# A change to a kernel

A Trainium2 kernel in Tile. Each change is traced through the code before it is run; then its result is given, and at the end why.

## The inputs

From the reference program:

~~~python
D_MODEL = 1024
BATCH = 1
SEQ = 256
DEPTH = 2
GRID_W = 64
CTX_LEN = 256
N_MIXERS = 2
N_ATTN_LAYERS = (DEPTH + 1) // 2
N_HGRN_LAYERS = DEPTH // 2
EPS = 1e-6
HEAD_DIM = 64
N_HEADS = D_MODEL // HEAD_DIM
N_KV_HEADS = 4
GROUP = N_HEADS // N_KV_HEADS
WINDOW = 128
BLOCK = 128
ROPE_THETA = 10000.0
ATTN_IN_W = (N_HEADS + 2 * N_KV_HEADS) * HEAD_DIM
HG_EXPAND = 128
HG_HEADS = D_MODEL // HG_EXPAND
HG_DK = HG_EXPAND
HG_DV = D_MODEL // HG_HEADS
HG_DF = HG_HEADS * HG_DK
HG_CHUNK = 32
HG_SPLITS = [HG_DF, 2 * HG_DF, 3 * HG_DF, 3 * HG_DF + D_MODEL]
HG_IN_W = 3 * HG_DF + 2 * D_MODEL
D_FF = 2816
CONV_W = 3
SWA_HEADS = 8
SWA_KV_HEADS = 2
SWA_HEAD_DIM = 64
SWA_WINDOW = 128
SWA_BLOCK = 128
GLA_HEADS = 4
GLA_DK = D_MODEL // 2 // GLA_HEADS
GLA_DV = D_MODEL // GLA_HEADS
GLA_GATE_RANK = 16
GLA_TAU = 16.0
GLA_CHUNK = 64
SWA_Q_W = SWA_HEADS * SWA_HEAD_DIM
SWA_KV_W = SWA_KV_HEADS * SWA_HEAD_DIM
GLA_K_W = GLA_HEADS * GLA_DK
GLA_V_W = GLA_HEADS * GLA_DV
def setup_inputs(seed=0):
    out = dict(first_inputs(seed))
    for name, value in second_inputs(seed + 1).items():
        if name != "x":
            out[name + "_2"] = value
    return out
def setup_inputs(seed=0):
    import zlib
    import numpy as np
    out = dict(_drawn_inputs(seed))
    spreads = {}
    factors = {'norm1_g': 3.311,
     'attn_q_gain': 8.0,
     'attn_k_gain': 8.0,
     'attn_sink': 8.0,
     'hgrn_o_gain': 4.027,
     'hgrn_lb_logits': 4.58,
     'ffn_conv_b': 7.127,
     'ffn1_norm_2': 4.309,
     'mix_norm_2': 3.1,
     'swa_q_norm_2': 8.0,
     'swa_k_norm_2': 8.0,
     'swa_sinks_2': 58.551,
     'gla_gate_bias_2': 3.032,
     'gla_out_norm_2': 6.448,
     'ffn2_norm_2': 5.189}
    for name, (base, spread) in spreads.items():
        noise = np.random.default_rng([zlib.crc32(name.encode()), seed]).standard_normal(out[name].shape)
        drawn = base * np.exp(spread * noise) if base else spread * noise
        out[name] = __import__('jax').numpy.asarray(drawn.astype(out[name].dtype))
    for name, factor in factors.items():
        out[name] = (out[name] * factor).astype(out[name].dtype)
    return out
~~~

## The kernel

This version passes the check below. Parts that the changes do not touch are left out, as marked.

~~~python
from contextlib import ExitStack
import numpy as np
import concourse.bacc as bacc
import concourse.bass as bass
import concourse.tile as tile
from concourse import mybir
from concourse.bass_utils import run_bass_kernel_spmd
F32 = mybir.dt.float32
F32R = mybir.dt.float32r
BF16 = mybir.dt.bfloat16
I32 = mybir.dt.int32
U8 = mybir.dt.uint8
# ... lines 13 to 15 left out
P = 128
D = 1024
T = 256
FF = 2816
NF = FF // P
EPS = 1e-6
NEG = -float(2 ** 100)
HALF = 1024
MAGIC = float(0x5F3759DF)
PHASES = ("l0", "l1", "s0", "s1")
LOW = [0, 1, 2, 3, 8, 9, 10, 11]
HIGH = [4, 5, 6, 7, 12, 13, 14, 15]
HEAD_COLS = np.concatenate([np.r_[LOW[c] * 64:LOW[c] * 64 + 64, HIGH[c] * 64:HIGH[c] * 64 + 64] for c in range(8)])
SWA_COLS = np.concatenate([np.r_[c * 64:c * 64 + 64, (4 + c) * 64:(4 + c) * 64 + 64] for c in range(4)])
VEC = [("ada_b", 96), ("norm1_g", 16), ("norm2_g", 16), ("conv_w", 132), ("conv_b", 44), ("q_gain", 1), ("k_gain", 1),
       ("o_gain", 1), ("lb", 16), ("ffn1_norm", 16), ("mix_norm", 16), ("ffn2_norm", 16), ("swa_q", 2), ("swa_k", 2),
       ("gla_bias", 8), ("gla_norm", 16), ("sink", 16), ("swa_sink", 16)]
VOFF = {}
NVEC = 0
# ... lines 35 to 41 stand in the diff
    COFF[_n] = NCST
    NCST += _w
WIDE = ("mm", "ax")
NARROW = ("mm",)
LEVELS = [1, 2, 4, 8, 16, 32, 64]
def constants():
    c = np.zeros((P, NCST), np.float32)
    def put(name, a):
        c[:a.shape[0], COFF[name]:COFF[name] + a.shape[1]] = a
    put("ident", np.eye(P, dtype=np.float32))
    pa = np.zeros((P, P), np.float32)
    pr = np.zeros((P, P), np.float32)
    for p in range(P):
        if (p % 32) < 16:
            pa[p + 16, p] = -1.0
        else:
            pa[p - 16, p] = 1.0
        if (p % 64) < 32:
            pr[p + 32, p] = -1.0
        else:
            pr[p - 32, p] = 1.0
    hs = np.zeros((P, 2), np.float32)
    hs[:64, 0] = 1.0
# ... lines 65 to 70 stand in the diff
    put("mlt", np.where(j < i, NEG, 0.0).astype(np.float32))
    put("mle", np.where(j <= i, NEG, 0.0).astype(np.float32))
    t = np.arange(T)
    d = np.arange(P) % 64
    inv = (np.float32(10000.0) ** (-np.arange(16, dtype=np.float32) / np.float32(16))).astype(np.float32)
    pos = np.where((d < 32)[:, None], (t // 64)[None, :], (t % 64)[None, :]).astype(np.float32)
    ang = pos * inv[d % 16][:, None]
    ra = np.concatenate([pa, np.cos(ang), np.sin(ang)], 1).astype(np.float32)
    inv = (np.float32(10000.0) ** (-np.arange(0, 64, 2, dtype=np.float32) / np.float32(64))).astype(np.float32)
    ang = t[None, :].astype(np.float32) * inv[d % 32][:, None]
    rr = np.concatenate([pr, np.cos(ang), np.sin(ang)], 1).astype(np.float32)
    return c, np.stack([ra, rr])
def level_masks():
    m = np.zeros((P, 7, 512), np.float32)
    s = np.arange(P)
    for li, L in enumerate(LEVELS):
        nb = P // (2 * L)
        blk = np.arange(64) // L
# ... lines 89 to 91 left out
    return m.reshape(P, -1)
class Act:
    def __init__(s, b, n, N, name):
        s.N = N
        s.per = 1024 // N
        nt = -(-n // s.per)
        s.h = [b.u4([P, s.per, N], F32R, f"{name}h{i}") for i in range(nt)]
        s.l = [b.u4([P, s.per, N], F32R, f"{name}l{i}") for i in range(nt)]
    def hi(s, k):
        return s.h[k // s.per][:, k % s.per, :]
    def lo(s, k):
        return s.l[k // s.per][:, k % s.per, :]
class Unit:
    pass
class Stream:
    LOOK = 3
    def __init__(s, b, dram):
        s.b, s.dram = b, dram
        s.specs = []
        s.halves = []
        s.raw = None
        s.cur = -1
        s.pos = HALF
# ... lines 115 to 124 stand in the diff
        b.nc.vector.tensor_tensor(out=lo, in0=src, in1=hi.bitcast(F32), op=ALU.subtract)
        s.halves.append((hi, lo))
    def prefetch(s, upto):
        upto = min(upto, 2 * s.dram.shape[0])
        while len(s.halves) < upto:
            s._emit()
    def block(s, spec, n=P):
        if s.pos + n > HALF:
            assert s.pos == HALF
            s.pos = 0
            s.cur += 1
            s.prefetch(s.cur + 1 + s.LOOK)
        hi, lo = s.halves[s.cur]
        r = (hi[:, s.pos:s.pos + n], lo[:, s.pos:s.pos + n])
        s.pos += n
        s.specs.append(spec)
        return r
def cols(i, n=P):
    return slice(i * n, (i + 1) * n)
class Kernel:
    def __init__(s, tc, ctx, a, out, phases=PHASES, taps=None):
        s.tc, s.nc, s.a, s.out, s.phases, s.taps = tc, tc.nc, a, out, phases, taps
        nc = s.nc
        s.cp = ctx.enter_context(tc.tile_pool(name="cp", bufs=1))
        s.wp = ctx.enter_context(tc.tile_pool(name="wp", bufs=2))
        s.up = ctx.enter_context(tc.tile_pool(name="up", bufs=2))
        s.pp = ctx.enter_context(tc.tile_pool(name="pp", bufs=4, space=bass.MemoryType.PSUM))
        s.ws = Stream(s, a["wst"])
        s.uid = 0
        s.mmi = 0
        s.mmseq = WIDE
        s.bg = []
        s.sides = []
    def tick(s, n=1):
        for _ in range(n):
            while s.bg:
                try:
                    next(s.bg[0])
# ... lines 163 to 165 left out
    def side(s, g):
        s.sides.append(g)
    def step(s, n=1):
        for _ in range(n):
            for g in list(s.sides):
                try:
                    next(g)
# ... lines 173 to 180 left out
    def nm(s, x):
        s.uid += 1
        return f"{x}_{s.uid}"
    def raw(s, name):
        return s.wp.tile([P, 2 * HALF], F32, tag="raw", name=name, bufs=2)
    def u4(s, shape, dt=F32, name="u"):
        return s.up.tile(shape, dt, tag="u4", name=s.nm(name), bufs=20)
    def t2(s, shape, dt=F32, name="t"):
        return s.up.tile(shape, dt, tag="t2", name=s.nm(name), bufs=14)
    def sm(s, n, name="s", dt=F32):
        return s.up.tile([P, n], dt, tag="sm", name=s.nm(name), bufs=24)
    def mm(s, name="mm"):
        s.mmi += 1
        tag = s.mmseq[s.mmi % len(s.mmseq)]
        return s.pp.tile([P, 512], F32, tag=tag, name=s.nm(name), bufs=3 if tag == "mm" else 5)
    def ax(s, name="ax"):
        return s.pp.tile([P, 512], F32, tag="ax", name=s.nm(name), bufs=5)
    def c(s, name, a=0, b=None):
        o = COFF[name]
        w = dict(CST)[name]
        return s.cst[:, o + a:o + (w if b is None else b)]
    def v(s, name, i, n=1):
        return s.vec[:, VOFF[name] + i:VOFF[name] + i + n]
    def ap(s, t, off, dims):
        return bass.AP(tensor=t.tensor, offset=t.offset + off, ap=[t.ap[0]] + [list(d) for d in dims])
    def load(s):
        nc = s.nc
        s.cst = s.cp.tile([P, NCST], F32, name="cst")
        s.vec = s.cp.tile([P, NVEC], F32, name="vec")
        s.msk = s.cp.tile([P, 7 * 512], U8, name="msk")
        s.XC = s.cp.tile([P, 8, 512], F32, name="XC")
        s.S = s.cp.tile([P, 8, 32], F32, name="S")
        s.mod = s.cp.tile([P, 2, 48, 2], F32, name="mod")
        s.s1 = s.cp.tile([P, 2, 16, 2], F32, name="s1")
        s.identr = s.cp.tile([P, P], F32R, name="identr")
        s.mskr = s.cp.tile([P, 3, P], F32R, name="mskr")
        s.lbt = s.cp.tile([P, 2, 8], F32, name="lbt")
# ... lines 218 to 227 stand in the diff
        for i, m in enumerate(("mgt", "mlt", "mle")):
            nc.vector.tensor_copy(s.mskr[:, i, :], s.c(m))
    def load_late(s):
        nc = s.nc
        for i in range(7):
            m = s.t2([P, 512], name="mk")
            nc.scalar.dma_start(out=m, in_=s.a["msk"][:, cols(i, 512)])
            nc.gpsimd.tensor_copy(s.msk[:, cols(i, 512)], m)
    def lower_bound(s):
# ... lines 237 to 241 left out
        nc.vector.tensor_tensor(out=e[:, 0:8], in0=l0, in1=mx, op=ALU.subtract)
        nc.vector.tensor_tensor(out=e[:, 8:16], in0=l1, in1=mx, op=ALU.subtract)
        nc.scalar.activation(e, e, AF.Exp)
        r = s.sm(8)
        nc.vector.tensor_tensor(out=r, in0=e[:, 0:8], in1=e[:, 8:16], op=ALU.add)
        nc.vector.reciprocal(r, r)
        p0 = s.sm(8)
        p1 = s.sm(8)
        nc.vector.tensor_tensor(out=p0, in0=e[:, 0:8], in1=r, op=ALU.mult)
        nc.vector.tensor_tensor(out=p1, in0=e[:, 8:16], in1=r, op=ALU.mult)
        nc.vector.tensor_tensor(out=p1, in0=p0, in1=p1, op=ALU.add)
        nc.vector.tensor_tensor(out=s.lbt[:, 0, :], in0=p1, in1=p0, op=ALU.subtract)
# ... lines 254 to 281 stand in the diff
        out = s.mod[:, l, g * 16:(g + 1) * 16, :].rearrange("p (j b) t -> p j b t", b=4)
        in0 = s.ap(pt, 0, [[32, 4], [128, 4], [1, 2]])
# ... lines 284 to 292 stand in the diff
        s.nc.vector.scalar_tensor_tensor(s.s1[:, l, which * 8:which * 8 + 8, :], s.mod[:, l, base:base + 8, :], 1.0,
                                         s.ap(gain, 0, [[1, 8], [0, 2]]), ALU.add, ALU.mult)
    def ada_vec(s, l):
        nc = s.nc
        sb = [s.u4([P, 1024], name="sb") for _ in range(2)]
        for st in range(2):
            nc.sync.dma_start(out=sb[st], in_=s.a["cb"][:, st])
            nc.scalar.activation(sb[st], sb[st], AF.Silu)
        for i in range(24):
            w = s.raw(s.nm("adav"))
            nc.sync.dma_start(out=w, in_=s.a["adat"][i])
            for j in range(2):
                for st in range(2):
                    junk = s.t2([P, 1024], BF16, name="junk")
                    nc.vector.scalar_tensor_tensor(junk, w[:, cols(j, 1024)], 1.0, sb[st], ALU.mult, ALU.mult,
                                                   accum_out=s.mod[:, l, 2 * i + j, st:st + 1])
            yield
        m = s.mod[:, l]
        nc.vector.tensor_tensor(out=m, in0=m, in1=s.ap(s.v("ada_b", l * 48, 48), 0, [[1, 48], [0, 2]]), op=ALU.add)
        s.ada_gain(l, 0)
        s.ada_gain(l, 1)
        yield
    def rsqrt(s, src, n, mul, add):
        nc = s.nc
        a, y, t = s.sm(n), s.sm(n), s.sm(n)
        nc.vector.tensor_scalar(a, src, mul, add, ALU.mult, ALU.add)
        nc.vector.tensor_scalar(y.bitcast(I32), a.bitcast(I32), -0.5, MAGIC, ALU.mult, ALU.add)
        for _ in range(3):
            nc.vector.tensor_tensor(out=t, in0=y, in1=y, op=ALU.mult)
            nc.vector.scalar_tensor_tensor(t, t, -0.5, a, ALU.mult, ALU.mult)
            nc.vector.scalar_tensor_tensor(y, t, 1.5, y, ALU.add, ALU.mult)
        return y
    def xstat(s, m, c0, N):
        nc = s.nc
        x = s.XC[:, m, c0:c0 + N]
        if m == 0:
            s.sqs = s.t2([P, N], name="sqs")
            nc.scalar.activation(s.sqs, x, AF.Square)
        else:
            q = s.t2([P, N], name="sq")
            nc.scalar.activation(q, x, AF.Square)
            nc.vector.tensor_tensor(out=s.sqs, in0=s.sqs, in1=q, op=ALU.add)
    def xgain(s, m, gain):
        nc = s.nc
        x = s.XC[:, m, :T]
        if gain[0] == "shift":
            l = gain[1]
            if m == 0:
                s.xg = Act(s, 8, T + 2, "xg")
                for h, lo in zip(s.xg.h, s.xg.l):
                    i = 3 * s.xg.h.index(h)
                    n = min(3, 8 - i)
                    b = s.mod[:, l, 24 + i:24 + i + n, :]
                    nc.scalar.copy(h[:, 0:n, T:T + 2], b)
                    nc.vector.tensor_tensor(out=lo[:, 0:n, T:T + 2], in0=b, in1=h[:, 0:n, T:T + 2].bitcast(F32), op=ALU.subtract)
            g = s.s1[:, l, 8 + m, 0:1]
        else:
            if m == 0:
                s.xg = Act(s, 8, T, "xg")
            g = s.v(gain[0], gain[1] * 8 + m)
        hi, lo = s.xg.hi(m)[:, 0:T], s.xg.lo(m)[:, 0:T]
        nc.scalar.activation(hi, x, AF.Copy, scale=g)
        nc.vector.scalar_tensor_tensor(lo, x, g, hi.bitcast(F32), ALU.mult, ALU.subtract)
    def xdone(s, m, nxt, st=0):
        if nxt is None:
            return
        if nxt[0] == "mod":
# ... lines 360 to 362 left out
        s.xstat(m, st * T, T)
    def xmod(s, m, st, l, which):
        if m == 0 and st == 0:
            s.xs = [s.u4([P, 2, 512], name="xs") for _ in range(4)]
        s.nc.gpsimd.tensor_scalar(s.xs[m // 2][:, m % 2, cols(st, T)], s.XC[:, m, cols(st, T)],
                                  s.s1[:, l, which * 8 + m, st:st + 1], None, ALU.mult)
    def colsum(s, sqs, N):
        ps = s.ax("ss")
        for t in range(N // P):
            s.nc.tensor.matmul(ps[:, t:t + 1], sqs[:, cols(t)], s.c("one", 0, 1), start=True, stop=True)
        return ps
    def rowbc(s, r, nt, ps):
        for t in range(nt):
            s.nc.tensor.matmul(ps[:, cols(t)], r[:, t:t + 1].to_broadcast([P, P]), s.c("ident"), start=True, stop=True)
    def headbc(s, r, nt, stride, o, ps):
        for t in range(nt):
            for hd in range(2):
                i = t * stride + o + hd
                s.nc.tensor.matmul(ps[64 * hd:64 * hd + 64, cols(t)], r[:, i:i + 1].to_broadcast([P, 64]), s.c("ident"),
                                   start=True, stop=True, tile_position=(0, 64 * hd))
    def norm_mod(s, sqs, l, which, st):
        nc = s.nc
        r = s.rsqrt(s.colsum(sqs, T)[:, 0:2], 2, 1.0 / D, EPS)
        yield
        ps = s.ax("rb")
        s.rowbc(r, 2, ps)
        if st == 0:
            s.h = Act(s, 8, 512, "h")
        sh = 0 if which == 0 else 24
        for k in range(8):
            t = s.t2([P, T], name="nt")
            nc.vector.tensor_tensor(out=t, in0=ps[:, :T], in1=s.xs[k // 2][:, k % 2, cols(st, T)], op=ALU.mult)
            b = s.mod[:, l, sh + k, st:st + 1]
            hi, lo = s.h.hi(k)[:, cols(st, T)], s.h.lo(k)[:, cols(st, T)]
            nc.scalar.activation(hi, t, AF.Identity, bias=b)
            nc.vector.scalar_tensor_tensor(lo, t, b, hi.bitcast(F32), ALU.add, ALU.subtract)
        yield
    def by_stream(s, wb, act, l, gidx, nxt, ns, pre=()):
        for st in range(ns):
            for m in range(8):
                ps = pre[m] if m < len(pre) else s.lin(wb(m), act, T, o=st * T)
                x = s.XC[:, m, cols(st, T)]
                s.nc.vector.scalar_tensor_tensor(x, ps[:, :T], s.mod[:, l, gidx + m, st:st + 1], x, ALU.mult, ALU.add)
                s.xdone(m, nxt, st)
                s.step()
            if nxt is not None and nxt[0] == "mod":
                s.side(s.norm_mod(s.sqs, nxt[1], nxt[2], st))
    def lin_late(s, wb, act, n):
        pss = [s.mm() for _ in range(2)]
        for m, ps in enumerate(pss):
            for k, w in enumerate(wb(m, range(n - 1))):
                s.mm3(ps[:, :T], w, act, k, T, k == 0, False)
        for m, ps in enumerate(pss):
            s.mm3(ps[:, :T], wb(m, [n - 1])[0], act, n - 1, T, False, True)
        return pss
    def lin_streams(s, wbs, act):
        pss = [s.mm() for _ in wbs]
        n = len(wbs[0])
        for ps, wb in zip(pss, wbs):
            for i in range(n):
                s.mm3(ps[:, :T], wb[i], act, i, T, i == 0, i == n - 1)
            s.step()
        s.flush()
        for i in range(n):
# ... lines 427 to 451 stand in the diff
    def norm_second_bc(s, r):
        nc = s.nc
        ps = s.ax("rb")
        s.rowbc(r, 2, ps)
        rb = s.up.tile([P, T], F32, tag="rb", name=s.nm("rb"), bufs=2)
        nc.vector.tensor_copy(rb, ps[:, :T])
        return rb
    def mm3(s, ps, w, act, k, N, first, last, o=0):
        t = s.nc.tensor
        hi, lo = act.hi(k)[:, o:o + N], act.lo(k)[:, o:o + N]
        t.matmul(ps, w[0], hi, start=first, stop=False)
        t.matmul(ps, w[0], lo, start=False, stop=False)
        t.matmul(ps, w[1], hi, start=False, stop=last)
    def mm3t(s, ps, w, act, k, tt, first, last):
        t = s.nc.tensor
        hi, lo = act.hi(k)[:, cols(tt)], act.lo(k)[:, cols(tt)]
        t.matmul(ps, hi, w[0], start=first, stop=False)
        t.matmul(ps, hi, w[1], start=False, stop=False)
        t.matmul(ps, lo, w[0], start=False, stop=last)
    def wblocks(s, name, l, m, ks, rows=None):
        return [s.ws.block((name, l, cols(k) if rows is None else rows[cols(k)], m)) for k in ks]
    def lin(s, wb, act, N, o=0):
        ps = s.mm()
        n = len(wb)
# ... lines 476 to 509 stand in the diff
            for t in range(4):
                nc.tensor.matmul(ss[:, t * 4 + 2 * c:t * 4 + 2 * c + 2], sq[:, cols(t)], s.c("hsel"), start=True, stop=True)
        rk = s.rsqrt(ss[:, 0:16], 16, 1.0 / 64, EPS)
# ... lines 513 to 521 stand in the diff
            nc.vector.tensor_tensor(out=kT[c], in0=rb, in1=kT[c], op=ALU.mult)
            s.rope(kT[c][:, 0:T])
            for hd in range(2):
                r, ro = s.hrow(hd), s.hrow(1 - hd)
                k = kT[c][r, :]
                nc.scalar.copy(kh[hd][r, c, :], k)
                nc.vector.tensor_tensor(out=kl[r, c, :], in0=k, in1=kh[hd][r, c, :].bitcast(F32), op=ALU.subtract)
                nc.vector.tensor_copy(kh[hd][ro, c, :], k)
        kk = kh, kl
        o = Act(s, 8, 512, "o")
        s.mmseq = NARROW
        sink = lambda c: s.v("sink", 2 * c, 2)
        aq = s.attn_q(pq, 512, s.v("q_gain", 0), sink(0), True)
        qq = next(aq)
        px = []
        for c in range(9):
# ... lines 538 to 540 left out
            pv = s.attn_pv0(c - 1, prev, vt, o) if c > 0 else iter(())
            if c == 0:
                next(aq)
            if c < 7:
                ps = s.mm()
                wb = s.wblocks("attn_w_in", 0, qcol(c + 1), range(8))
                for k in range(4):
                    s.mm3(ps, wb[k], h, k, 512, k == 0, False)
            next(sc, None)
            next(pv, None)
            s.tick()
            if c < 7:
                for k in range(4, 8):
                    s.mm3(ps, wb[k], h, k, 512, False, k == 7)
                aq = s.attn_q(ps, 512, s.v("q_gain", 0), sink(c + 1), True)
                qq = next(aq)
            next(pv, None)
            next(sc, None)
            s.tick()
            if c < 7:
                next(aq)
            next(pv, None)
            next(sc, None)
        s.drain()
        s.mmseq = WIDE
        s.by_stream(lambda m: s.wblocks("attn_w_out", 0, cols(m), range(8), HEAD_COLS), o, 0, 16, ("mod", 0, 1), 2)
    def rope_load(s, i):
        s.rt = s.cp.tile([P, 640], F32, tag="rt", name=s.nm("rt"))
        s.nc.scalar.dma_start(out=s.rt, in_=s.a["rope"][i])
    def rope(s, x):
        nc = s.nc
        pr = s.ax("rope")
# ... lines 573 to 576 left out
        nc.vector.tensor_tensor(out=x, in0=t[:, 0, :], in1=t[:, 1, :], op=ALU.add)
    def hrow(s, hd):
        return slice(64 * hd, 64 * hd + 64)
    def attn_q(s, ps, N, gain, sink, parts=False):
        nc = s.nc
        nt = N // P
        sq = s.t2([P, N], name="sqq")
        nc.scalar.activation(sq, ps[:, :N], AF.Square)
        q = s.t2([P, N], name="qg")
        nc.scalar.activation(q, ps[:, :N], AF.Copy, scale=gain)
# ... lines 587 to 589 left out
        ss = s.ax("ssq")
        for t in range(nt):
            nc.tensor.matmul(ss[:, 2 * t:2 * t + 2], sq[:, cols(t)], s.c("hsel"), start=True, stop=True)
        r.scl = s.rsqrt(ss[:, 0:2 * nt], 2 * nt, 1.0, 64 * EPS)
        r.nscl = s.sm(2 * nt)
# ... lines 595 to 598 left out
        if parts:
            r.hl = [s.t2([P, N], F32R, name="qhl") for _ in range(2)]
            for hd in range(2):
                a, b = s.hrow(hd), s.hrow(1 - hd)
                nc.scalar.copy(r.hl[hd][a, :], q[a, :])
                nc.vector.tensor_tensor(out=r.hl[hd][b, :], in0=q[a, :], in1=r.hl[hd][a, :].bitcast(F32), op=ALU.subtract)
        yield
    def softmax(s, pss, t0, nt, W, qq, sink, name):
        nc = s.nc
        scl, nscl, nsink = qq.scl, qq.nscl, qq.nsink
        n = 2 * nt
        mx, nm, es, sm = s.sm(n), s.sm(n), s.sm(n), s.sm(n)
        for hd in range(2):
            nc.vector.tensor_reduce(out=mx[:, hd * nt:(hd + 1) * nt], in_=pss[hd][:, 0:nt * W].rearrange("p (t w) -> p t w", t=nt),
                                    axis=AX.X, op=ALU.max)
        ps = []
# ... lines 615 to 632 left out
    def attn_scores0(s, c, qq, kk, sink, px):
# ... lines 634 to 641 left out
        for t in range(2):
            pss = [s.ax("sc") for _ in range(2)]
# ... lines 644 to 648 left out
        pss = [s.ax("sc") for _ in range(2)]
# ... lines 650 to 654 left out
    def attn_pv0(s, c, pr, vt, o):
# ... lines 656 to 663 left out
                    nc.tensor.transpose(ptx[:, kt * 256 + t * 128:kt * 256 + t * 128 + 128], px[t][hd][:, 0, cols(kt)], s.c("ident"))
# ... lines 665 to 671 left out
                nc.tensor.transpose(ptc[:, cols(t)], px[t][hd][:, 0, cols(2 + kt)], s.c("ident"))
            for t in range(2):
                nc.tensor.transpose(ptc[:, cols(2 + t)], pc[hd][:, t, cols(kt)], s.c("ident"))
# ... lines 675 to 682 left out
        for kt in range(2):
            for hd in range(2):
                nc.tensor.matmul(po[r[hd], :], vt[:, 2 + kt, vc[hd]], tcs[2 * hd + kt], start=kt == 0, stop=False,
                                 tile_position=(0, 64 * hd))
        for kt in range(2):
            for hd in range(2):
                nc.tensor.matmul(po[r[hd], 0:256], vt[:, kt, vc[hd]], tx[hd][:, cols(kt, 256)], start=False, stop=kt == 1,
                                 tile_position=(0, 64 * hd))
        s.split(o.hi(c), o.lo(c), po)
        yield
    def ffn_first(s, l, h, ns, nxt):
        nc = s.nc
        N = T * ns
        up = lambda m: (s.wblocks("ffn_w_up", l, cols(m), range(8)), s.wblocks("ffn_w_up", l, cols(NF + m), range(8)))
        parts = [range(0, 8), range(8, 15), range(15, 22)] if ns == 2 else [range(22)]
        rb = None
        for pi, part in enumerate(parts):
            hid = Act(s, len(part), N, "hid")
            pre = {}
            last = pi == len(parts) - 1
            for i, m in enumerate(part):
# ... lines 704 to 708 left out
                else:
# ... lines 710 to 714 left out
                    if m == 0:
                        rb = s.norm_second_bc(r)
# ... lines 717 to 752 left out
    def hgrn(s, h):
        nc = s.nc
        W = "hgrn_w_in"
        s.mmseq = NARROW
        oT = [s.u4([P, 4, T], name="oT") for _ in range(2)]
        units = [Unit() for _ in range(4)]
        for _ in s.hgrn_proj(units[0], 0, h):
# ... lines 760 to 775 left out
        s.mmseq = WIDE
# ... lines 777 to 794 left out
    def hgrn_proj(s, r, u, h):
        nc = s.nc
        W = "hgrn_w_in"
# ... lines 798 to 803 left out
        wb = lambda d, hh: s.wblocks(W, 0, cols(8 + (1 - d) * 8 + 2 * u + hh), range(8))
# ... lines 805 to 820 left out
        pss = [s.mm() if i < 3 else s.ax() for i in range(4)]
# ... lines 822 to 827 left out
        for i, ps in enumerate(pss):
# ... lines 829 to 840 left out
    def hgrn_act2(s, r, u):
# ... lines 842 to 847 left out
        for t in (r.Gc, r.U):
            for hh in range(2):
                hd = 2 * u + hh
                nc.scalar.activation(t[:, :, hh, :], t[:, :, hh, :], AF.Ln, scale=s.lbt[:, 1, hd:hd + 1],
                                     bias=s.lbt[:, 0, hd:hd + 1])
    def hgrn_levels(s, r, u):
# ... lines 854 to 861 left out
        one = s.c("one", 0, 1).to_broadcast([P, T - 1])
# ... lines 863 to 888 left out
        for i in range(4):
            hh, tt = i // 2, i % 2
# ... lines 891 to 908 left out
    def hgrn_out(s, r, oT):
# ... lines 910 to 936 left out
            nc.tensor.matmul(ss[:, i:i + 1], sq[:, i // 2, cols(i % 2)], s.c("one", 0, 1), start=True, stop=True)
        rs = s.rsqrt(ss[:, 0:4], 4, 1.0 / 128, EPS)
        yield
        rb = s.ax("rbo")
# ... lines 941 to 943 left out
    def level_mm_hgrn(s, E, L, li, Ad):
# ... lines 945 to 947 left out
        for i in range(8):
            d, hh, tt = i // 4, (i // 2) % 2, i % 2
# ... lines 950 to 955 left out
    def ffn_second(s, names, l, nxt):
# ... lines 957 to 959 left out
        rb = None
        st = {}
        def finish(m, pg, pu):
            t = s.t2([P, T], name="gt")
            nc.vector.tensor_tensor(out=t, in0=pg[:, :T], in1=st["rb"], op=ALU.mult)
# ... lines 965 to 977 left out
                nc.vector.tensor_scalar(rh, st["rb"], 0.5, None, ALU.mult)
# ... lines 979 to 986 left out
    def mix(s, l, nxt):
        nc = s.nc
        W = "w_in_2"
# ... lines 990 to 992 left out
        lin = lambda base, m: s.lin(s.wblocks(W, l, cc(base, m), range(8)), h, T)
# ... lines 994 to 1000 left out
        s.mmseq = NARROW
# ... lines 1002 to 1007 left out
        pk = [lin(kb0, 0)]
        r = s.norm_second()
        pk.append(lin(kb0, 1))
        rb = s.norm_second_bc(r)
# ... lines 1012 to 1048 left out
        pv = lin(va0, 0)
# ... lines 1050 to 1055 left out
        for c in range(4):
            pq = s.lin(s.wblocks(W, l, qa0 + SWA_COLS[cols(c)], range(8)), h, T)
# ... lines 1058 to 1062 left out
            if c == 0:
                pt = s.ax("svp")
                for tt in range(2):
                    nc.tensor.transpose(pt[:, cols(tt)], vT[:, cols(tt)], s.c("ident"))
                nc.scalar.copy(sw.vt, pt[:, :T].rearrange("p (a b) -> p a b", a=2))
            s.step()
        for hf in range(2):
            pss = [s.mm() for _ in range(2)]
# ... lines 1071 to 1091 left out
        s.mmseq = WIDE
# ... lines 1093 to 1118 left out
    def gla_levels(s, r, K, U, V, q):
# ... lines 1120 to 1133 left out
        for hf in range(2):
            pd = s.ax("gpd")
            for i in range(4):
                hh, tt = 2 * hf + i // 2, i % 2
# ... lines 1138 to 1142 left out
        for li, L in enumerate(LEVELS + [128]):
# ... lines 1144 to 1147 left out
            if L < 128:
                nb = 64 // L
                for i in range(8):
                    hh, tt = i // 2, i % 2
                    nc.tensor.matmul(pl[:, cols(i, 64)], E[:, hh, cols(tt)], s.ap(E, hh * 256 + tt * 128 + L, [[2 * L, nb], [1, L]]),
                                     start=True, stop=True)
                xx = 4 * nb
# ... lines 1155 to 1163 left out
    def gla_out(s, r, vb, ob):
        nc = s.nc
        Ad, Ac = r.Ad, r.Ac
        sqs = []
        rs = []
        for i in range(7):
            if i < 4:
# ... lines 1171 to 1173 left out
                for j in range(2):
                    po = s.ax("gpo")
                    vc = slice(hh * 256 + j * 128, hh * 256 + j * 128 + 128)
# ... lines 1177 to 1182 left out
            if 1 <= i < 5:
                sq = sqs[i - 1]
                ss = s.ax("ssb")
                for tt in range(2):
                    for j in range(2):
                        nc.tensor.matmul(ss[:, tt:tt + 1], sq[:, j, cols(tt)], s.c("one", 0, 1), start=j == 0, stop=j == 1)
                rs.append(s.rsqrt(ss[:, 0:2], 2, 1.0 / 256, EPS))
            if 2 <= i < 6:
                hh = i - 2
                ps = s.ax("rbb")
                s.rowbc(rs[hh], 2, ps)
# ... lines 1194 to 1196 left out
    def swa_k(s, sw, l, ps, rb):
        nc = s.nc
        kT = sw.kT = s.t2([P, T], name="skT")
        nc.vector.tensor_tensor(out=kT, in0=ps[:, :T], in1=rb, op=ALU.mult)
# ... lines 1201 to 1203 left out
        ss = s.ax("ssk")
        for t in range(2):
            nc.tensor.matmul(ss[:, 2 * t:2 * t + 2], sq[:, cols(t)], s.c("hsel"), start=True, stop=True)
        rk = s.rsqrt(ss[:, 0:4], 4, 1.0 / 64, EPS)
        yield
        pb = s.ax("rbk")
# ... lines 1210 to 1227 left out
    def swa_scores(s, sw, c, g, l, qq, px):
# ... lines 1229 to 1231 left out
        W = 128 * (g + 1)
        pss = [s.ax("sc") for _ in range(2)]
        for hd in range(2):
            rr = slice(64 * hd, 64 * hd + 64)
            nc.tensor.matmul(pss[hd][:, 0:W], q[rr, cols(g)], kT[rr, 0:W], start=True, stop=False)
            if g == 1:
                nc.tensor.matmul(pss[hd][:, 0:128], s.identr, s.mskr[:, 2, :], start=False, stop=False)
            nc.tensor.matmul(pss[hd][:, W - 128:W], s.identr, s.mskr[:, 0, :], start=False, stop=True)
        px[c, g] = s.softmax(pss, g, 1, W, qq, sink, "p0")
    def swa_pt(s, px, c):
# ... lines 1242 to 1244 left out
        for hd in range(2):
            pt = s.ax("spt")
            nc.tensor.transpose(pt[:, 0:128], p0[hd][:, 0, :], s.c("ident"))
            nc.tensor.transpose(pt[:, 128:256], p1[hd][:, 0, 0:128], s.c("ident"))
            nc.tensor.transpose(pt[:, 256:384], p1[hd][:, 0, 128:256], s.c("ident"))
            t = s.t2([P, 384], name="stx")
            nc.scalar.copy(t, pt[:, 0:384])
            tx.append(t)
        return tx
    def swa_pv(s, sw, c, tx, o):
        nc = s.nc
        po = s.ax("spo")
        r = [slice(64 * hd, 64 * hd + 64) for hd in range(2)]
        for hd in range(2):
            nc.tensor.matmul(po[r[hd], 0:256], sw.vt[:, 0, r[hd]], tx[hd][:, 0:256], start=True, stop=False, tile_position=(0, 64 * hd))
        for hd in range(2):
            nc.tensor.matmul(po[r[hd], 128:256], sw.vt[:, 1, r[hd]], tx[hd][:, 256:384], start=False, stop=True,
                             tile_position=(0, 64 * hd))
        s.split(o.hi(c), o.lo(c), po[:, :T])
    def build(s):
        nc = s.nc
        ph = s.phases
# ... lines 1267 to 1285 stand in the diff
                s.bg = [s.ada_vec(1)]
            s.ffn_first(0, s.h, 2, ("mod", 1, 0) if "l1" in ph else None)
        else:
            s.load_late()
            s.lower_bound()
        if "l1" in ph:
            if "l0" not in ph:
                s.bg = [s.ada_vec(1)]
                s.drain()
                for st in range(2):
                    for m in range(8):
                        s.xdone(m, ("mod", 1, 0), st)
                    s.side(s.norm_mod(s.sqs, 1, 0, st))
# ... lines 1299 to 1302 left out
        else:
            if "s0" in ph or "s1" in ph:
# ... lines 1305 to 1307 left out
        if "s0" in ph or "s1" in ph:
            s.rope_load(1)
        for l in range(2):
# ... lines 1311 to 1314 left out
            s.ffn_second(("ffn2_w_gate_2", "ffn2_w_up_2", "ffn2_w_down_2"), l, ("ffn1_norm", 1) if l == 0 and "s1" in ph else None)
        for i in range(4):
            nc.sync.dma_start(out=s.out[:, 2 * i:2 * i + 2, :], in_=s.XC[:, 2 * i:2 * i + 2, 0:s.out.shape[2]])
def feat(a):
    a = np.asarray(a)
    return np.ascontiguousarray(a.reshape(-1, P).T)
def layout(inp):
    g = {k: np.asarray(v) for k, v in inp.items()}
    x = np.concatenate([g["x"][0], g["ctx"][0]], 0).T
# ... lines 1324 to 1330 stand in the diff
    arr["cb"] = np.ascontiguousarray(np.broadcast_to(cc[None], (P, 2, D)))
    two = lambda a: np.concatenate([a, a], 0)
    sink = g["attn_sink"][0][np.array([[LOW[c], HIGH[c]] for c in range(8)]).reshape(-1)]
    ssink = g["swa_sinks_2"][:, np.array([[c, 4 + c] for c in range(4)]).reshape(-1)].reshape(-1)
    parts = {
        "ada_b": feat(g["ada_b"]), "norm1_g": feat(g["norm1_g"]), "norm2_g": feat(g["norm2_g"]),
        "conv_w": feat(g["ffn_conv_w"]), "conv_b": feat(g["ffn_conv_b"]),
        "q_gain": two(g["attn_q_gain"].T), "k_gain": two(g["attn_k_gain"].T), "o_gain": g["hgrn_o_gain"].T,
        "lb": feat(g["hgrn_lb_logits"]), "ffn1_norm": feat(g["ffn1_norm_2"]), "mix_norm": feat(g["mix_norm_2"]),
# ... lines 1340 to 1343 left out
    arr["vec"] = np.ascontiguousarray(np.concatenate([parts[n] for n, _ in VEC], 1))
    assert arr["vec"].shape == (P, NVEC)
    arr["cst"], arr["rope"] = constants()
    arr["msk"] = level_masks()
    arr["gw"] = np.ascontiguousarray(g["gla_w_gate_2"].transpose(1, 0, 2))
    glr = g["w_in_2"][:, :, 3840:3856]
    arr["glr"] = np.ascontiguousarray(glr.reshape(2, 8, P, 16).transpose(0, 2, 1, 3))
    return arr, g
def pack(specs, g, nch):
    buf = np.zeros((nch, P, 2 * HALF), np.float32)
    pos = 0
    for name, l, rows, c in specs:
        w = g[name][l][rows]
        w = w[:, c]
        n = w.shape[1]
        ch, o = divmod(pos, 2 * HALF)
        buf[ch, :, o:o + n] = w
# ... lines 1361 to 1367 stand in the diff
    a = {}
    for k, sh in SHAPES.items():
        a[k] = nc.dram_tensor(f"in_{k}_dram", sh, F32, kind="ExternalInput").ap()
    a["wst"] = nc.dram_tensor("in_wst_dram", (nchunk, P, 2 * HALF), F32, kind="ExternalInput").ap()
    out = nc.dram_tensor("out_0_dram", (P, 8, width), F32, kind="ExternalOutput").ap()
    with tile.TileContext(nc) as tc, ExitStack() as ctx:
        k = Kernel(tc, ctx, a, out, phases)
        k.build()
    return nc, k.ws.specs
def kernel(**inputs):
    nc, specs = build()
    arr, g = layout(inputs)
    arr["wst"] = pack(specs, g, NCHUNK)
    r = run_bass_kernel_spmd(nc, [{f"in_{k}_dram": v for k, v in arr.items()}], core_ids=[0])
    o = np.asarray(r.results[0]["out_0_dram"])
    return np.ascontiguousarray(o.transpose(2, 1, 0).reshape(1, T, D))
~~~

## The check

Each version is built for the chip and then run in the instruction-level simulator with its race detector on. The run must end, and the outputs must be finite and agree with the reference within bounds. A version can fail by a data race, a semaphore race, a deadlock, NaN or inf, wrong values, a read of memory that it has not written, or a refusal by the build. The simulator fills memory that was never written with NaN and refuses most reads of bytes that still belong to an earlier tile. Tile gives a tile its slot at its first write; tiles of one tag take their slots in the order in which the code first writes them, while other ready work may be reordered; a deadlock over slots is found when the kernel is built.

## Change 1, to the kernel above

~~~diff
--- before.py
+++ after.py
@@ -35,7 +35,7 @@
 for _n, _w in VEC:
     VOFF[_n] = NVEC
     NVEC += _w
-CST = [("ident", 128), ("hsel", 2), ("one", 2), ("mgt", 128), ("mlt", 128), ("mle", 128)]
+CST = [("ident", 128), ("hsel", 2), ("one", 2), ("sel", 2), ("mgt", 128), ("mlt", 128), ("mle", 128)]
 COFF = {}
 NCST = 0
 for _n, _w in CST:
@@ -65,6 +65,10 @@
     hs[64:, 1] = 1.0
     put("hsel", hs)
     put("one", np.ones((P, 2), np.float32))
+    sel = np.zeros((P, 2), np.float32)
+    for g in range(2):
+        sel[g::32, g] = 1.0
+    put("sel", sel)
     i = np.arange(P)[:, None]
     j = np.arange(P)[None, :]
     put("mgt", np.where(j > i, NEG, 0.0).astype(np.float32))
@@ -115,10 +119,14 @@
     def _emit(s):
         b = s.b
         i = len(s.halves)
+        part = slice((i % 2) * HALF, (i % 2 + 1) * HALF)
         if i % 2 == 0:
             s.raw = b.raw(f"raw{i}")
+        if i < 4:
+            b.nc.sync.dma_start(out=s.raw[:, part], in_=s.dram[i // 2][:, part])
+        elif i % 2 == 0:
             b.nc.sync.dma_start(out=s.raw, in_=s.dram[i // 2])
-        src = s.raw[:, (i % 2) * HALF:(i % 2 + 1) * HALF]
+        src = s.raw[:, part]
         hi = b.wp.tile([P, HALF], F32R, tag="whi", name=f"whi{i}", bufs=5)
         lo = b.wp.tile([P, HALF], F32R, tag="wlo", name=f"wlo{i}", bufs=5)
         b.nc.scalar.copy(hi, src)
@@ -218,10 +226,10 @@
         s.eps = s.cp.tile([P, 1], F32, name="epst")
         c2 = s.cp.tile([P, 8, 2], F32, name="c2")
         nc.sync.dma_start(out=c2, in_=s.a["c"])
-        nc.sync.dma_start(out=s.XC[:, 0:4], in_=s.a["x"][:, 0:4])
-        nc.sync.dma_start(out=s.XC[:, 4:8], in_=s.a["x"][:, 4:8])
+        for i in range(4):
+            nc.sync.dma_start(out=s.XC[:, 2 * i:2 * i + 2], in_=s.a["x"][:, 2 * i:2 * i + 2])
+        nc.scalar.dma_start(out=s.cst, in_=s.a["cst"])
         nc.scalar.dma_start(out=s.vec, in_=s.a["vec"])
-        nc.scalar.dma_start(out=s.cst, in_=s.a["cst"])
         nc.gpsimd.memset(s.S, 0.0)
         nc.scalar.activation(s.S[:, :, 0:2], c2, AF.Silu)
         nc.vector.tensor_copy(s.identr, s.c("ident"))
@@ -254,28 +262,17 @@
         nc.vector.tensor_scalar(s.lbt[:, 1, :], s.lbt[:, 0, :], -1.0, 1.0, ALU.mult, ALU.add)
     def ada(s, l, g):
         nc = s.nc
-        if g == 0:
-            w0 = [s.u4([P, 1024], name="adah") for _ in range(16)]
-            for i in range(16):
-                nc.sync.dma_start(out=w0[i], in_=s.a["ada"][cols(i // 2), cols(i % 2, 1024)])
-            yield
-        ps = s.ax("ada") if g == 0 else s.mm("ada")
+        ps = s.mm("ada")
         for k in range(8):
-            if g == 0:
-                w2 = w0[2 * k:2 * k + 2]
-                ws = [w2[j // 2][:, cols(j % 2, 512)] for j in range(4)]
-            else:
-                w = s.raw(s.nm("adaw"))
-                nc.sync.dma_start(out=w, in_=s.a["ada"][cols(k), g * 2048:(g + 1) * 2048])
-                ws = [w[:, cols(j, 512)] for j in range(4)]
+            w = s.raw(s.nm("adaw"))
+            nc.sync.dma_start(out=w, in_=s.a["ada"][cols(k), cols(g - 1, 2048)])
             for j in range(4):
-                nc.tensor.matmul(ps[32 * j:32 * j + 32, :], s.S[:, k, :], ws[j], start=k == 0, stop=k == 7,
+                nc.tensor.matmul(ps[32 * j:32 * j + 32, :], s.S[:, k, :], w[:, cols(j, 512)], start=k == 0, stop=k == 7,
                                  tile_position=(0, 32 * j))
             yield
         sb = s.t2([P, 512], name="adas")
         nc.vector.tensor_copy(sb, ps)
-        if g:
-            yield
+        yield
         pt = s.ax("adat")
         for b in range(4):
             nc.tensor.transpose(pt[:, cols(b)], sb[:, cols(b)], s.c("ident"))
@@ -284,9 +281,70 @@
         ab = s.v("ada_b", l * 48 + g * 16, 16)
         in1 = s.ap(ab, 0, [[4, 4], [1, 4], [0, 2]])
         nc.vector.tensor_tensor(out=out, in0=in0, in1=in1, op=ALU.add)
-        if g != 1:
-            s.ada_gain(l, g // 2)
-        yield
+        if g == 2:
+            s.ada_gain(l, 1)
+        yield
+    def start(s):
+        nc = s.nc
+        s.mmseq = NARROW
+        wa = []
+        for k in range(8):
+            wa.append([s.u4([P, 1024], name="adah") for _ in range(2)])
+            for i in range(2):
+                nc.sync.dma_start(out=wa[k][i], in_=s.a["ada0"][k, i])
+            if k % 2 == 0:
+                s.ws.prefetch(k // 2 + 1)
+        for m in range(8):
+            s.xstat(m, 0, 512)
+        r = s.rsqrt(s.colsum(s.sqs, 512)[:, 0:4], 4, 1.0 / D, EPS)
+        rb = s.ax("rb")
+        s.rowbc(r, 4, rb)
+        xs = [s.u4([P, 2, 512], name="xs") for _ in range(4)]
+        for k in range(8):
+            nc.vector.tensor_tensor(out=xs[k // 2][:, k % 2, :], in0=rb, in1=s.XC[:, k, :], op=ALU.mult)
+        h = Act(s, 8, 512, "h")
+        sb = {}
+        def ada_mm(k):
+            ps = s.mm("ada")
+            for i in range(8):
+                j = i % 4
+                nc.tensor.matmul(ps[32 * j:32 * j + 32, :T], s.S[:, i, :], wa[k][i // 4][:, cols(j, T)], start=i < 4, stop=i >= 4,
+                                 tile_position=(0, 32 * j))
+            sb[k] = s.t2([P, T], name="adas")
+            nc.vector.tensor_copy(sb[k], ps[:, :T])
+        def ada_sel(k):
+            pt = s.ax("adat")
+            for b in range(2):
+                nc.tensor.matmul(pt[:, 2 * b:2 * b + 2], sb[k][:, cols(b)], s.c("sel"), start=True, stop=True)
+            mod, s1 = s.mod[:, 0], s.s1[:, 0]
+            nc.vector.tensor_tensor(out=s.ap(mod, 2 * k, [[16, 2], [1, 2]]), in0=s.ap(pt, 0, [[2, 2], [1, 2]]),
+                                    in1=s.ap(s.v("ada_b", k), 0, [[8, 2], [0, 2]]), op=ALU.add)
+            nc.vector.tensor_scalar(s1[:, k, :], mod[:, 8 + k, :], 1.0, s.v("norm1_g", k), ALU.add, ALU.mult)
+            x = xs[k // 2][:, k % 2, :]
+            for st in range(2):
+                xx = x[:, cols(st, T)]
+                g, b = s1[:, k, st:st + 1], mod[:, k, st:st + 1]
+                nc.scalar.activation(h.hi(k)[:, cols(st, T)], xx, AF.Identity, scale=g, bias=b)
+                nc.vector.tensor_scalar(xx, xx, g, b, ALU.mult, ALU.add)
+            nc.vector.tensor_tensor(out=h.lo(k), in0=x, in1=h.hi(k).bitcast(F32), op=ALU.subtract)
+        ada_mm(0)
+        ada_sel(0)
+        pk = [s.mm() for _ in range(2)]
+        pv = [s.ax("v") for _ in range(4)]
+        for k in range(8):
+            if k < 7:
+                ada_mm(k + 1)
+            first, last = k == 0, k == 7
+            for c in range(2):
+                w = s.ws.block(("attn_w_in", 0, cols(k), slice(1024 + c * 128, 1152 + c * 128)))
+                s.mm3(pk[c], w, h, k, 512, first, last)
+            if k < 7:
+                ada_sel(k + 1)
+            w = s.ws.block(("attn_w_in", 0, cols(k), slice(1280, 1536)), 256)
+            for i in range(4):
+                s.mm3t(pv[i][:, :256], w, h, k, i, first, last)
+        s.mmseq = WIDE
+        return h, pk, pv
     def ada_gain(s, l, which):
         base = 32 if which else 8
         gain = s.v("norm2_g" if which else "norm1_g", l * 8, 8)
@@ -427,25 +485,6 @@
             for ps, wb in zip(pss, wbs):
                 s.mm3(ps[:, T:2 * T], wb[i], act, i, T, i == 0, i == n - 1, T)
         return pss
-    def norm_start(s, l, which, N):
-        nc = s.nc
-        nt = N // P
-        r = s.rsqrt(s.colsum(s.sqs, N)[:, 0:nt], nt, 1.0 / D, EPS)
-        ps = s.ax("rb")
-        s.rowbc(r, nt, ps)
-        s.xs = [s.u4([P, 2, N], name="xs") for _ in range(4)]
-        for k in range(8):
-            nc.vector.tensor_tensor(out=s.xs[k // 2][:, k % 2, :], in0=ps[:, :N], in1=s.XC[:, k, :N], op=ALU.mult)
-        yield
-        h = Act(s, 8, N, "h")
-        for k in range(8):
-            for st in range(N // T):
-                x = s.xs[k // 2][:, k % 2, cols(st, T)]
-                nc.scalar.activation(h.hi(k)[:, cols(st, T)], x, AF.Identity, scale=s.s1[:, l, which * 8 + k, st:st + 1],
-                                     bias=s.mod[:, l, k, st:st + 1])
-                nc.vector.tensor_scalar(x, x, s.s1[:, l, which * 8 + k, st:st + 1], s.mod[:, l, k, st:st + 1], ALU.mult, ALU.add)
-            nc.vector.tensor_tensor(out=h.lo(k), in0=s.xs[k // 2][:, k % 2, :], in1=h.hi(k).bitcast(F32), op=ALU.subtract)
-        yield h
     def norm_second(s):
         r = s.rsqrt(s.colsum(s.sqs, T)[:, 0:2], 2, 1.0 / D, EPS)
         return r
@@ -476,34 +515,16 @@
         for i, w in enumerate(wb):
             s.mm3(ps[:, :N], w, act, i, N, i == 0, i == n - 1, o)
         return ps
-    def lin_group(s, wbs, act, N):
-        pss = [s.mm() for _ in wbs]
-        n = len(wbs[0])
-        for i in range(n):
-            for ps, wb in zip(pss, wbs):
-                s.mm3(ps[:, :N], wb[i], act, i, N, i == 0, i == n - 1)
-        return pss
-    def lin_tok(s, name, l, csel, n, act, tiles):
-        pss = [s.mm() if i < 3 else s.ax() for i in range(len(tiles))]
-        for k in range(8):
-            w = s.ws.block((name, l, cols(k), csel), n)
-            for i, tt in enumerate(tiles):
-                s.mm3t(pss[i][:, :n], w, act, k, tt, k == 0, k == 7)
-        return pss
     def split(s, hi, lo, src):
         s.nc.scalar.copy(hi, src)
         s.nc.vector.tensor_tensor(out=lo, in0=src, in1=hi.bitcast(F32), op=ALU.subtract)
-    def attention0(s, h):
+    def attention0(s, h, pk, pv):
         nc = s.nc
         ident = s.c("ident")
         qcol = lambda c: HEAD_COLS[cols(c)]
-        kcol = lambda c: 1024 + np.arange(c * 128, c * 128 + 128)
-        wk = [s.wblocks("attn_w_in", 0, kcol(c), range(8)) for c in range(2)]
-        wq = s.wblocks("attn_w_in", 0, qcol(0), range(8))
-        pk0, pk1, pq = s.lin_group(wk + [wq], h, 512)
         kT = [s.t2([P, 512], name="kT") for _ in range(2)]
         ss = s.ax("ssk")
-        for c, ps in enumerate((pk0, pk1)):
+        for c, ps in enumerate(pk):
             sq = s.t2([P, 512], name="sqk")
             nc.scalar.activation(sq, ps, AF.Square)
             nc.scalar.activation(kT[c], ps, AF.Copy, scale=s.v("k_gain", 0))
@@ -513,9 +534,9 @@
         kh = [s.up.tile([P, 2, 512], F32R, tag="E", name=s.nm("kh"), bufs=2) for _ in range(2)]
         kl = s.u4([P, 2, 512], F32R, name="kl")
         vt = s.u4([P, 4, 256], name="vt")
-        pv = s.lin_tok("attn_w_in", 0, slice(1280, 1536), 256, h, range(4))
         for i, ps in enumerate(pv):
             nc.scalar.copy(vt[:, i, :], ps[:, :256])
+        pq = s.lin(s.wblocks("attn_w_in", 0, qcol(0), range(8)), h, 512)
         for c in range(2):
             rb = s.ax("rbk")
             s.headbc(rk, 4, 4, 2 * c, rb)
@@ -1267,19 +1288,10 @@
         s.load()
         n2 = {"l0": None, "l1": None}
         if "l0" in ph:
+            h, pk, pv = s.start()
             s.rope_load(0)
-            for m in range(8):
-                s.xstat(m, 0, 512)
-            ada = s.ada(0, 0)
-            next(ada)
-            nrm = s.norm_start(0, 0, 512)
-            next(nrm)
-            for _ in ada:
-                pass
-            s.ws.prefetch(3)
-            h = next(nrm)
             s.bg = [s.ada(0, 1), s.ada(0, 2)]
-            s.attention0(h)
+            s.attention0(h, pk, pv)
             s.load_late()
             s.lower_bound()
             if "l1" in ph:
@@ -1324,7 +1336,9 @@
     arr = {}
     arr["x"] = np.ascontiguousarray(x.reshape(8, P, 512).transpose(1, 0, 2))
     arr["c"] = np.ascontiguousarray(np.stack([feat(g["c"][0]), feat(g["c_ctx"])], 2))
-    arr["ada"] = np.ascontiguousarray(g["ada_w"][0])
+    arr["ada"] = np.ascontiguousarray(g["ada_w"][0][:, 2 * D:])
+    w0 = g["ada_w"][0][:, :2 * D].reshape(2, 4, P, 2, 8, P)
+    arr["ada0"] = np.ascontiguousarray(w0.transpose(4, 0, 2, 1, 3, 5).reshape(8, 2, P, 1024))
     wt = g["ada_w"][1].T.reshape(24, 2, P, D)
     arr["adat"] = np.ascontiguousarray(wt.transpose(0, 2, 1, 3).reshape(24, P, 2 * D))
     cc = np.stack([g["c"][0], g["c_ctx"]])
@@ -1361,7 +1375,7 @@
         pos += n
     return buf
 NCHUNK = 306
-SHAPES = {"x": (P, 8, 512), "c": (P, 8, 2), "ada": (D, 6 * D), "adat": (24, P, 2 * D), "cb": (P, 2, D), "vec": (P, NVEC), "cst": (P, NCST), "msk": (P, 7 * 512),
+SHAPES = {"x": (P, 8, 512), "c": (P, 8, 2), "ada": (D, 4 * D), "ada0": (8, 2, P, 1024), "adat": (24, P, 2 * D), "cb": (P, 2, D), "vec": (P, NVEC), "cst": (P, NCST), "msk": (P, 7 * 512),
           "rope": (2, P, 640), "gw": (16, 2, 512), "glr": (2, P, 8, 16)}
 def build(phases=PHASES, nchunk=NCHUNK, width=T):
     nc = bacc.Bacc("TRN2", target_bir_lowering=False, num_devices=1)
~~~

### Trace

**Step 1. Hunks in order.**
- `CST` gains `("sel", 2)`, so the offsets of `mgt`, `mlt`, `mle` move by 2 and `NCST` goes from 516 to 518.
- `constants` fills `sel`.
- `_emit`: halves 0 to 3 load by half (tag `raw`, 2 slots); later ones load by pair.
- `load`: x arrives in four DMAs, and `cst` before `vec`.
- `ada`: the g == 0 path goes; the weight index becomes `cols(g - 1, 2048)`.
- New `start`: tags `u4`, `t2`, `sm`, `mm`, `ax`; tiles `mod`, `s1`; the weight stream.
- `norm_start`, `lin_group` and `lin_tok` are removed.
- `attention0` takes `pk, pv`; `pq` moves after the `vt` copies.
- `build` calls `start`.
- `layout` and `SHAPES`: `ada` shrinks, `ada0` appears.

**Step 2. Constants.** `put` and `c` both use `COFF`, so the shift is consistent. `sel[g::32, g] = 1.0` sets partitions g, 32+g, 64+g, 96+g. In bytes, `cst` goes from 2064 to 2072 per partition, and both round to 2080 with 32-byte padding. The printed tiles total roughly 210,000 bytes against about 212,800, so the margin is under 5 KiB. The new requests are `u4` at 4096, `t2` at up to 2048 and `sm(4)`. None exceeds a width its tag already holds ([P,1024] F32, [P,512] F32, 16 columns), and no `bufs` changes. The footprint does not grow.

**Step 3. Weight layout of `ada0`.** The reshape `(2, 4, P, 2, 8, P)` reads row = 512·a + 128·j + p and column = 1024·b + 128·k + c. The transpose gives (k, a, p, j, b, c), and the last three fold to 4·2·128 = 1024. In `ada_mm`, i = 5 takes `wa[k][1][:, cols(1, 256)]`, which is rows 512+128 = 640 onward. `s.S[:, 5, :]` is also chunk 5. The 256 columns are shift block k, then scale block k. The match holds for i = 0 (row 0) and i = 7 (row 896).

**Step 4. Does the accumulation inside `ada_mm` keep its partial sums?** i = 0..3 write quadrants 0..3 with start true; i = 4..7 add to the same quadrants. The Trainium skill's PSUM page says `first_mm` clears bits over the bank and only the quadrants written, so start at i = 1 spares quadrant 0. Each quadrant gets chunks j and j+4. All 128 partitions are written, because M = 32 each, with zero columns from `memset(s.S, 0.0)`. The copy to `sb[k]` thus reads written data.

**Step 5. `ada_sel`.** `sb[:, cols(b)]` as stationary and `sel` as moving give [128 features, 2 streams], summed over the four quadrants. b = 1 starts a second group in the same bank, but b = 0 is finished and only bits are cleared. The output AP offset is 2k with steps 16 and 1: mod entries k and k+8, both streams. `ada_b` gives k and k+8. `s1[:, k, :]` is (mod[8+k] + 1)·norm1_g[k], the same value as `ada_gain(0, 0)`. Only `pt` is a PSUM tensor input of the add, within the one allowed. The scalar operands are fp32, one immediate and one pointer, or two pointers of one dtype.

**Step 6. Normalised input.** `xs` holds rb·x; hi and the in-place affine use `g` and `b` of stream st; lo is the difference. The loop name `b` is rebound only after its first loop ended. `h` is bound before the first call. Every k from 0 to 7 is covered: sel(0) before the loop, then sel(k+1) for k < 7. At trip k, `mm3` reads h.hi(k), filled by the preceding trip. That closes read-before-write.

**Step 7. `u4` slots, 20.** First writes: 16 `wa`, 4 `xs`, total 20. h.h[0] and h.l[0] come 21st and 22nd in `ada_sel(0)`. `ada_mm(0)` has already read both tiles of `wa[0]`, so two slots free. sel(2) needs two more; `wa[1]` and `wa[2]` are read by then. sel(6) completes eight; `wa[0]` to `wa[6]` are read. No cycle arises. In attention, `kl` and `vt` follow with `wa` and `xs` gone.

**Step 8. PSUM slots.** mm has 3, in write order ada0, ada1, pk0, pk1, ada2, and so on. pk1 takes ada0's slot after its copy; ada2 takes ada1's. From then two are held and one turns. ax has 5: ss, rb, adat0, adat1, pv0..pv3, adat2. rb's last reader is the xs multiply and adat0's is the `mod` add, both before pv. With four pv held, one slot serves adat2 to adat7. `ss` ("ssk") then takes that fifth slot in `attention0`, after adat7's add. The pk readers are the Square and Copy there; the pv readers are the `vt` copies, printed before `pq`.

`pq`: mmi is 8 + 2 + 1 = 11 under WIDE, so `WIDE[1]` is "ax". By its first write, pv0 has been copied out. With `pq` held, `rbk` and `rope` have four other slots. Closed.

**Step 9. mmi parity.** Formerly six calls stood before the loop; now there are eleven, so later WIDE phases alternate from the other tag. Could a held group overfill mm? The printed holders take two (`lin_late`) or `len(wbs)` in `lin_streams`; two to four alternate as at most 2 and 2, against 3 and 5. Some `lin_streams` callers are left out, so this stays a small remainder.

**Step 10. Weight stream.** Per trip the stream uses 128+128+256 = 512 columns; a half is 1024. k = 0,1 use half 0; k = 6,7 use half 3; position 1024 meets the assertion exactly. pq takes half 4, giving five halves in all, as the former 2+1+2, so the 306 chunks stay right. Specs are appended in call order and `pack` follows them. The V slice has width 256, matching n.

Slots of `whi`/`wlo`, 5: prefetches in `start` emit halves 0..3. k = 2 emits half 4. k = 4 emits half 5, which needs half 0, whose readers (k = 0,1) are already written. pq emits half 7, which needs half 2, read at k = 4,5. No block is held across a release.

Raw: half 0 writes `raw0[:, 0:1024]`; half 1 writes the other part before its copy. raw2 is likewise, with no `adaw` tile between. raw4 is loaded whole at i = 4 and i = 5 reads it. At the first `ada` tick the stream has emitted an even number, 8, as formerly.

**Step 11. `ada` for g = 1, 2.** `ada` is now ada_w[0][:, 2D:], 4096 wide; `cols(0, 2048)` and `cols(1, 2048)` are the old columns 2048 and 4096. `ada_gain(l, 1)` runs at g == 2, and gain 0 is made in `start`. `s.S` and `mod` are persistent.

**Step 12. Ordering and removed names.** The x quarters cover chunks 0..7 before `xstat`, and Tile derives waits from tile accesses. `rope_load(0)` still precedes the first `rope`. Printed lines show no caller of `lin_group`, `lin_tok`, `norm_start`, or of `s.xs` before `xmod` sets it; the left-out lines cannot be checked.

**Step 13. Weighing.** No printed line yields a fault. The riskiest new access is h taking slots of `wa` while all 20 are full. It is closed by `ada_mm(0)` standing before `ada_sel(0)` and by `ada_mm(k + 1)` before `ada_sel(k + 1)`. The PSUM interleave of pk, pv and the ada tiles is next, closed by exact counts of 2+1 and 4+1. What remains is the parity shift and unseen callers. The forecast is a pass.

Verdict before the run: it passes the check (chance of passing: 86 in 100).

### Result

The version passed the check.

## Why change 1 passed

A near version deadlocked:

~~~text
DeadlockException: Deadlock detected!
Tile rt_1313_11313 (needed by I-11314, InstDMACopy from kernel.py::589) is waiting for a slot of tag 'rt' of pool 'cp' (bufs=1); all of that tag's slots are held by rt_72_547.
Tile adat_56_290 (needed by I-291, InstMatmult from kernel.py::316) is waiting for a slot of tag 'ax' of pool 'pp' (bufs=5); all of that tag's slots are held by rb_29_188, v_47_229, v_48_230, v_49_231, v_50_232.
Tile whi6_496 (needed by I-498, InstTensorCopy from kernel.py::132) is waiting for a slot of tag 'whi' of pool 'wp' (bufs=5); all of that tag's slots are held by whi1_111, whi2_125, whi3_138, whi4_326, whi5_410.
[cut]
~~~

From that version to this one:

~~~diff
--- before.py
+++ after.py
@@ -301,4 +301,6 @@
         s.rowbc(r, 4, rb)
         xs = [s.u4([P, 2, 512], name="xs") for _ in range(4)]
+        for k in range(8):
+            nc.vector.tensor_tensor(out=xs[k // 2][:, k % 2, :], in0=rb, in1=s.XC[:, k, :], op=ALU.mult)
         h = Act(s, 8, 512, "h")
         sb = {}
@@ -320,5 +322,4 @@
             nc.vector.tensor_scalar(s1[:, k, :], mod[:, 8 + k, :], 1.0, s.v("norm1_g", k), ALU.add, ALU.mult)
             x = xs[k // 2][:, k % 2, :]
-            nc.vector.tensor_tensor(out=x, in0=rb, in1=s.XC[:, k, :], op=ALU.mult)
             for st in range(2):
                 xx = x[:, cols(st, T)]
~~~

The place that decides is tag `ax`, which has `bufs=5`. `pv = [s.ax("v") for _ in range(4)]` keeps four slots from trip k = 0 until the `vt` copies. Each later `adat` therefore needs the fifth, and `rb` must be finished by then. In this version the loop `for k in range(8):` placed before `h = Act(s, 8, 512, "h")` makes all eight reads of `rb` before any `pv` write. One slot then serves `adat` for k = 2 to 7.

The near version read `rb` inside `ada_sel`, so its last read stood in `ada_sel(7)`. Its message names `adat_56_290` waiting for `ax` while `rb_29_188` and `v_47_229` to `v_50_232` hold all five. Counting names in the code makes `adat_56` the tile of `ada_sel(2)`. Tag `u4` takes its slots in the order of first writes, and `xs[2]` and `xs[3]` are first written after `h.h[1]` and `h.l[1]`, which need the `mod` and `s1` made from that tile, so the reads of `rb` for k = 4 to 7 sit behind the blocked write. The `pv` groups cannot end either, since they need `h` for k = 2 to 7. `whi6_496` and `rt_1313_11313` are likely consequences.

The slot count comes from the code. The rule that tag order follows first writes comes from the check's text, and the held slots from the message. Numerically the two versions compute the same values. The near version gave no program, so nothing reached a chip.

The trace in hindsight. Step 8 decided it: "rb's last reader is the xs multiply", before `pv`, leaving the 4+1 count. Step 13 ranked the `u4` reuse first, but the near version broke on `ax`, which it placed next.

Step 10 is false in "At the first `ada` tick the stream has emitted an even number, 8". In the printed lines the c = 0 trip calls `s.wblocks` before `s.tick()`. Then `cur` is 5, `prefetch(9)` runs, and 9 halves are out, an odd number. `raw8` then keeps one `raw` slot and `adaw` takes the other, which is free.

The pass settles, for the build and the simulator, the parity shift of step 9 and the unseen callers of steps 9 and 12, both resting on left-out lines.

To carry over. When accumulators are held open across a loop that also takes short-lived tiles of the same tag, count the slots at the second and third trips, and check that every earlier tile of that tag has its last read before the held ones are written or has a slot to spare.
